# A change to a kernel

A Trainium2 kernel in raw Bass. Each change is traced through the code before it is run; then its result is given, and at the end why.

## The inputs

From the reference program:

~~~python
D_MODEL = 1024
BATCH = 1
SEQ = 256
DEPTH = 2
HEAD_DIM = 64
ATT_WIDTH = D_MODEL // 2
ATT_HEADS = ATT_WIDTH // HEAD_DIM
SG_WIDTH = D_MODEL // 4
SG_GROUPS = 4
SG_GROUP_DIM = SG_WIDTH // SG_GROUPS
CONV_WIDTH = D_MODEL // 4
MIX_WIDTH = ATT_WIDTH + SG_WIDTH + CONV_WIDTH
Q_OFF = 0
K_OFF = Q_OFF + ATT_WIDTH
V_OFF = K_OFF + ATT_WIDTH
SGU_OFF = V_OFF + ATT_WIDTH
SGV_OFF = SGU_OFF + SG_WIDTH
CA_OFF = SGV_OFF + SG_WIDTH
CG_OFF = CA_OFF + CONV_WIDTH
IN_COLS = CG_OFF + CONV_WIDTH
MOBA_BLOCK = 256
MOBA_TOPK = 3
Q_CHUNK = 128
SG_CHUNK = 128
CONV_TAPS = 31
ROPE_THETA = 10000.0
N_EXPERTS = 16
N_EXPERT_GROUPS = 4
EXPERTS_PER_GROUP = N_EXPERTS // N_EXPERT_GROUPS
TOP_K = 2
D_EXPERT = D_MODEL // 2
LN_EPS = 1e-5
NEG = -1e30
DEEPNORM_ALPHA = (2.0 * DEPTH) ** 0.25
DEEPNORM_BETA = (8.0 * DEPTH) ** -0.25
kernel_name = "hymba_moba_gmlp_conformer_grouped_moe"
_drawn_inputs = setup_inputs
def setup_inputs(seed: int = 0) -> dict:
    key = jax.random.key(seed)
    ks = jax.random.split(key, 24)
    f32 = jnp.float32
    nrm = lambda k, shape, sc: jax.random.normal(k, shape, f32) * sc
    gain = lambda k, shape: 1.0 + 0.02 * jax.random.normal(k, shape, f32)
    return {
        "x": jax.random.normal(ks[0], (BATCH, SEQ, D_MODEL), f32),
        "ln_in_g": gain(ks[1], (D_MODEL,)),
        "ln_in_b": nrm(ks[2], (D_MODEL,), 0.02),
        "w_in": nrm(ks[3], (DEPTH, D_MODEL, IN_COLS), D_MODEL ** -0.5),
        "w_out": nrm(ks[4], (DEPTH, MIX_WIDTH, D_MODEL), MIX_WIDTH ** -0.5 * DEEPNORM_BETA),
        "sg_ln_g": gain(ks[5], (DEPTH, SG_WIDTH)),
        "sg_ln_b": nrm(ks[6], (DEPTH, SG_WIDTH), 0.02),
        "sg_w": nrm(ks[7], (DEPTH, SG_GROUPS, SG_CHUNK, SG_CHUNK), SG_CHUNK ** -0.5),
        "sg_b": gain(ks[8], (DEPTH, SG_GROUPS, SG_CHUNK)),
        "conv_w": nrm(ks[9], (DEPTH, CONV_TAPS, CONV_WIDTH), CONV_TAPS ** -0.5),
        "conv_b": nrm(ks[10], (DEPTH, CONV_WIDTH), 0.02),
        "conv_ln_g": gain(ks[11], (DEPTH, CONV_WIDTH)),
        "conv_ln_b": nrm(ks[12], (DEPTH, CONV_WIDTH), 0.02),
        "ln_mix_g": gain(ks[13], (DEPTH, D_MODEL)),
        "ln_mix_b": nrm(ks[14], (DEPTH, D_MODEL), 0.02),
        "w_router": nrm(ks[15], (D_MODEL, N_EXPERTS), D_MODEL ** -0.5),
        "router_bias": nrm(ks[16], (N_EXPERTS,), 0.01),
        "w_gate": nrm(ks[17], (DEPTH, N_EXPERTS, D_MODEL, D_EXPERT), D_MODEL ** -0.5),
        "w_up": nrm(ks[18], (DEPTH, N_EXPERTS, D_MODEL, D_EXPERT), D_MODEL ** -0.5),
        "w_down": nrm(ks[19], (DEPTH, N_EXPERTS, D_EXPERT, D_MODEL), D_EXPERT ** -0.5 * DEEPNORM_BETA),
        "ln_ffn_g": gain(ks[20], (DEPTH, D_MODEL)),
        "ln_ffn_b": nrm(ks[21], (DEPTH, D_MODEL), 0.02),
    }
def setup_inputs(seed=0):
    import zlib
    import numpy as np
    out = dict(_drawn_inputs(seed))
    spreads = {}
    factors = {'sg_ln_g': 14.596,
     'sg_ln_b': 17.202,
     'sg_b': 4.627,
     'conv_b': 3.012,
     'conv_ln_g': 4.413,
     'conv_ln_b': 8.0}
    for name, (base, spread) in spreads.items():
        noise = np.random.default_rng([zlib.crc32(name.encode()), seed]).standard_normal(out[name].shape)
        drawn = base * np.exp(spread * noise) if base else spread * noise
        out[name] = __import__('jax').numpy.asarray(drawn.astype(out[name].dtype))
    for name, factor in factors.items():
        out[name] = (out[name] * factor).astype(out[name].dtype)
    return out
~~~

## The kernel

This version passes the check below. Parts that the changes do not touch are left out, as marked.

~~~python
import math
from contextlib import ExitStack
import numpy as np
import concourse.bass as bass
from concourse import mybir
ALU = mybir.AluOpType
ACT = mybir.ActivationFunctionType
AX_X = mybir.AxisListType.X
F32 = mybir.dt.float32
BF16 = mybir.dt.bfloat16
I32 = mybir.dt.int32
P = 128
SEQ = 256
TB = SEQ // P
D = 1024
KC = D // P
DEPTH = 2
HD = 64
# ... lines 19 to 26 left out
EXPERTS = 16
EGROUPS = 4
PER_GROUP = EXPERTS // EGROUPS
DE = 512
FC = DE // P
PAIRS = EXPERTS // 2
# ... lines 33 to 36 left out
ALPHA = (2.0 * DEPTH) ** 0.25
SCALE = HD ** -0.5
BANK = 512
UNIT = 4096
RING = 8
SLABS = 5 + 2
PAIR_UNITS = 6
LAYER_UNITS = SLABS + PAIR_UNITS * PAIRS
SLAB_COLS = [2048, 0, 512, 1536, 1024]
BODY = 4
# ... lines 47 to 56 stand in the diff
    inv = (10000.0 ** (-np.arange(half, dtype=np.float64) / half)).astype(np.float32)
    ang = np.arange(SEQ, dtype=np.float32)[:, None] * inv[None, :]
    for b in range(TB):
        t[:, T_COS + b * half:T_COS + (b + 1) * half] = np.cos(ang[b * P:(b + 1) * P].astype(np.float64))
        t[:, T_SIN + b * half:T_SIN + (b + 1) * half] = np.sin(ang[b * P:(b + 1) * P].astype(np.float64))
    t[:, T_IOTA:T_IOTA + SLOTS] = np.arange(SLOTS)
# ... lines 63 to 69 stand in the diff
def trunk(nc, x, ln_in_g, ln_in_b, w_in, w_out, sg_ln_g, sg_ln_b, sg_w, sg_b, conv_w, conv_b,
          conv_ln_g, conv_ln_b, ln_mix_g, ln_mix_b, w_router, router_bias, w_gate, w_up, w_down,
          ln_ffn_g, ln_ffn_b, table, out):
    with ExitStack() as ctx:
        def sb(name, shape, dt=F32):
            return ctx.enter_context(nc.sbuf_tensor(name, [P] + shape, dt))
        def sem(name):
            return ctx.enter_context(nc.semaphore(name))
        bank = [ctx.enter_context(nc.psum_tensor(f"bank{i}", [P, BANK], F32)) for i in range(8)]
        ring = sb("ring", [RING, UNIT])
# ... lines 80 to 85 stand in the diff
        uv = sb("uv", [TB, 2 * SG])
        v_rows = mix[:, :, 0:ATT]
# ... lines 88 to 99 stand in the diff
        ones_bf = sb("ones_bf", [P], BF16)
        ident_bf = sb("ident_bf", [P], BF16)
        mask_bf = sb("mask_bf", [2 * P], BF16)
        half_neg = sb("half_neg", [1])
        stats = sb("stats", [TB, 2, 6])
        mv = sb("mv", [TB, 2])
        n_ln = TB + DEPTH * LN_TILES
        var_eps = sb("var_eps", [n_ln])
        rstd = sb("rstd", [n_ln])
# ... lines 109 to 123 left out
        by_cos = [area_b[:, i * 1024:i * 1024 + 512] for i in range(2)]
        by_sin = [area_b[:, i * 1024 + 512:i * 1024 + 1024] for i in range(2)]
        qkT = area_b[:, 0:2048].rearrange("p (i c t) -> p i c t", i=2, c=HEADS // 2)
        probT = area_b[:, :].rearrange("p (g n) -> p g n", g=6)
        xe = area_a[:, 0:1024].rearrange("p (c s) -> p c s", c=KC)
        silu = area_a[:, 1024:1536]
        hid = area_a[:, 1536:2048]
        hidT = area_a[:, 2048:2560].rearrange("p (c s) -> p c s", c=FC)
        y = area_b[:, 0:1024]
# ... lines 133 to 139 stand in the diff
        orders = area_b[:, 0:3 * P]
        cmp = area_b[:, 2048:2048 + 2 * TB * EXPERTS * PER_GROUP].rearrange("p (i n) -> p i n", i=2)
# ... lines 142 to 155 stand in the diff
        casts = sem("casts")
        pool_const = sem("pool_const")
# ... lines 158 to 170 stand in the diff
        glu_ready = sem("glu_ready")
        convT_pe = sem("convT_pe")
# ... lines 173 to 186 left out
        probT_pe = sem("probT_pe")
        probT_ready = sem("probT_ready")
# ... lines 189 to 196 stand in the diff
        before_pe = sem("before_pe")
        routed = sem("routed")
        acc_init = sem("acc_init")
        dve_step = sem("dve_step")
        class Pass:
            def __init__(self, name, used_sem, landed_sems, unit0, used0, pair0, rounds):
# ... lines 203 to 207 left out
                self.used = used_sem
# ... lines 209 to 214 left out
        for l in range(DEPTH):
# ... lines 216 to 221 left out
            passes.append((m, o))
# ... lines 223 to 226 left out
        def bcast_row(ap1d, n):
            return ap1d.rearrange("(a n) -> a n", a=1).to_broadcast([P, n])
        block = ctx.enter_context(nc.Block())
# ... lines 230 to 239 stand in the diff
                sp.dma_start(sgb_rows, sg_b.rearrange("l g t -> (l g) t")).then_inc(setup_in, 16)
# ... lines 241 to 248 stand in the diff
                        sp.dma_start(dst[:, :, i, :],
                                     src.rearrange("(a l) n -> a l n", a=1).to_broadcast([P, DEPTH, SG]))\
                          .then_inc(small_in, 16)
            def load_slab(l, i, n):
                if n >= RING:
                    sp.wait_ge(used, n - RING + 1)
                dst = unit_at(n).rearrange("p (c n) -> p c n", c=KC)
                if i < 5:
                    src = w_in[l].rearrange("(p c) n -> p c n", c=KC)[:, :, SLAB_COLS[i]:SLAB_COLS[i] + BANK]
                else:
                    src = w_out[l].rearrange("(p c) n -> p c n", c=KC)[:, :, (i - 5) * BANK:(i - 4) * BANK]
                sp.dma_start(dst, src).then_inc(landed[n % RING], 16)
            def load_pairs(l, ps, rnd, it):
                for j in range(BODY):
                    first = it * (2 * BODY) + 2 * j
                    for u in range(PAIR_UNITS):
                        k = PAIR_UNITS * j + u
                        turn = rnd * (ITERS * BODY * PAIR_UNITS) + it * (BODY * PAIR_UNITS)
                        sp.wait_ge(ps.used, turn + (ps.used0 + k - RING + 1))
                        half = u // 2 if u < 4 else u - 4
# ... lines 269 to 272 left out
                        src = w[:, bass.ds(first, 2), half * 2048:(half + 1) * 2048]
# ... lines 274 to 276 left out
            for l in range(DEPTH):
# ... lines 278 to 284 left out
                with sp.Fori(0, ITERS) as it:
                    load_pairs(l, main, 0, it)
                sp.wait_ge(routed, l + 1)
                n = sp.value_load(fullest[0:1, l:l + 1], min_val=0, max_val=SEQ)
                with sp.If(n > SLOTS):
                    sp.wait_ge(used, (l + 1) * LAYER_UNITS)
                    sp.sem_inc(more.used, RING)
                    with sp.Fori(0, ROUNDS - 1) as rnd:
                        with sp.Fori(0, ITERS) as it:
# ... lines 294 to 300 stand in the diff
        def _(pe):
            pe.wait_ge(table_in, 16)
            def setup():
                pe.wait_ge(setup_in, 16 * 4)
                pe.wait_ge(sgw_masked, 1)
                nt = DEPTH * TAPS + DEPTH
                for cb in range(CB):
                    pe.transpose(bank[3][:, cb * nt:(cb + 1) * nt], taps_rows[:, cb * P:(cb + 1) * P],
                                 ident[0:nt, 0:nt])
                pe.transpose(bank[3][:, 256:256 + DEPTH * GROUPS], sgb_rows,
                             ident[0:DEPTH * GROUPS, 0:DEPTH * GROUPS]).then_inc(setup_pe, 1)
                for n in range(DEPTH * GROUPS):
# ... lines 313 to 327 stand in the diff
                for c in range(KC):
                    mm = pe.matmul(dst[:, :], xT[:, c, b * P:(b + 1) * P], w[:, c, :],
                                   start=c == 0, stop=c == KC - 1)
                if b == TB - 1:
                    mm.then_inc(used, 1)
# ... lines 333 to 336 left out
            def experts(l, ps, rnd, it):
                s = ps.s
                pairs_before = rnd * PAIRS + it * BODY
                def nth(name, j, k=1, per=1):
                    pe.wait_ge(s[name], pairs_before * per + ((ps.pair0 + j) * per + k))
# ... lines 342 to 346 left out
                def gather(j):
                    nth("pick", j, 1, 2)
                    for c in range(KC):
                        for b in range(TB):
                            mm = pe.matmul(bank[c // 4][:, (c % 4) * P:(c % 4 + 1) * P], h[:, b, c::KC],
                                           pick[:, b, :], start=b == 0, stop=b == TB - 1)
                        if c % 4 == 3:
                            mm.then_inc(s["gathered"], 1)
                    nth("pick", j, 2, 2)
                    if j >= 2:
                        nth("added", j - 2, 3, 4)
                    elif j == 1:
                        nth("back", 0)
                    for b in range(TB):
# ... lines 361 to 368 stand in the diff
                                k = 4 * (u // 2) + c
                                mm = pe.matmul(bank[2 + u % 2][e * SLOTS:(e + 1) * SLOTS, :],
                                               xe[:, k, e * SLOTS:(e + 1) * SLOTS], w[:, e, c, :],
                                               start=k == 0, stop=k == KC - 1)
# ... lines 373 to 382 stand in the diff
                    for u in range(2):
                        w = landed_unit(PAIR_UNITS * j + 4 + u).rearrange("p (e c n) -> p e c n", e=2, c=2)
                        for n in range(2):
                            for c in range(2):
                                for e in range(2):
                                    k = 2 * u + c
                                    mm = pe.matmul(bank[5 + n][e * SLOTS:(e + 1) * SLOTS, :],
                                                   hidT[:, k, e * SLOTS:(e + 1) * SLOTS],
                                                   w[:, e, c, n * BANK:(n + 1) * BANK],
                                                   start=k == 0, stop=k == FC - 1)
                        mm.then_inc(ps.used, 1)
                def combine(j):
                    nth("y", j, 2, 2)
# ... lines 396 to 401 stand in the diff
                                       y[:, n * BANK:(n + 1) * BANK], start=True, stop=True)
                        mm.then_inc(s["comb"], 1)
                gather(0)
                for j in range(BODY):
# ... lines 406 to 423 stand in the diff
                    for c in range(KC):
                        mm = pe.matmul(bank[4 + k // 2][:, (k % 2) * SEQ:(k % 2 + 1) * SEQ],
                                       w[:, c, k * P:(k + 1) * P], xT[:, c, :], start=c == 0, stop=c == KC - 1)
                mm.then_inc(used, 1)
# ... lines 428 to 510 left out
                                       v_rows[:, kb, hd * HD:(hd + 1) * HD], start=kb == 0, stop=kb == 1)
                mm.then_inc(pv_pe, 1)
# ... lines 513 to 538 stand in the diff
                pe.matmul(bank[5][:, 0:16], before_bf[:, :], mask_row[:, 0, :], start=True, stop=True)
                pe.matmul(bank[5][:, 16:32], ones_bf[:, :], mask_row[:, 0, :], start=True, stop=False)
                pe.matmul(bank[5][:, 16:32], before_bf[:, :], mask_row[:, 1, :], start=False, stop=True)
                pe.matmul(bank[5][:, 32:48], ones_bf[:, :], mask_row[:, 0, :], start=True, stop=False)
# ... lines 543 to 548 stand in the diff
                n = pe.value_load(fullest[0:1, l:l + 1], min_val=0, max_val=SEQ)
                with pe.If(n > SLOTS):
                    with pe.Fori(0, ROUNDS - 1) as rnd:
                        with pe.Fori(0, ITERS) as it:
# ... lines 553 to 562 stand in the diff
                    act.activation(xT[:, 0:4, b * P:(b + 1) * P],
                                   bank[2 * b][:, :].rearrange("p (c t) -> p c t", c=4), ACT.Copy).then_inc(tr_act, 1)
            def experts(l, ps, rnd, it):
                s = ps.s
                pairs_before = rnd * PAIRS + it * BODY
                units_before = pairs_before * PAIR_UNITS
                def nth(name, j, k=1, per=1):
                    act.wait_ge(s[name], pairs_before * per + ((ps.pair0 + j) * per + k))
                def tokens(j):
                    for half in range(2):
                        nth("gathered", j, half + 1, 2)
                        act.activation(xe[:, 4 * half:4 * half + 4, :],
                                       bank[half][:, :].rearrange("p (c s) -> p c s", c=4), ACT.Copy)\
                           .then_inc(s["xe"], 1)
                    nth("pick_t", j)
                    act.activation(back[j % 2], bank[7][:, 0:SEQ].rearrange("p (b t) -> p b t", b=TB), ACT.Copy)\
                       .then_inc(s["back"], 1)
                tokens(0)
                for j in range(BODY):
                    act.wait_ge(ps.used, units_before + (ps.used0 + PAIR_UNITS * j + 4))
                    act.activation(silu, bank[2][:, :], ACT.Silu).then_inc(s["silu"], 1)
                    if j < BODY - 1:
                        tokens(j + 1)
                    act.wait_ge(ps.used, units_before + (ps.used0 + PAIR_UNITS * (j + 1)))
# ... lines 587 to 598 stand in the diff
                for b in range(TB):
                    act.activation(uv[:, b, :], bank[6 + b][:, :], ACT.Gelu_apprx_tanh).then_inc(gelu_ready, 1)
                for b in range(TB):
                    act.wait_ge(qkT_pe, 4 * l + 2 * b + 1)
                    act.activation(qkT[:, 0, :, b * P:(b + 1) * P],
                                   bank[b][:, :].rearrange("p (c t) -> p c t", c=4), ACT.Copy).then_inc(qkT_act, 1)
                act.wait_ge(v0_pe, l + 1)
                act.activation(v_rows[:, 0, :], bank[4][:, :], ACT.Copy).then_inc(v_ready, 1)
                for qb in range(TB):
                    act.wait_ge(max_ready, TB * l + qb + 1)
                    for hd in range(HEADS):
                        if qb == 0:
                            src, dst = bank[6 + hd % 2][:, (hd // 2) * P:(hd // 2 + 1) * P], prob0[:, hd, :]
                        else:
                            src = bank[2 * (hd // 4) + hd % 2][:, (hd // 2 % 2) * SEQ:(hd // 2 % 2 + 1) * SEQ]
                            dst = prob1[:, hd, :]
                        act.activation(dst, src, ACT.Exp, bias=neg_max[:, qb, hd:hd + 1], scale=SCALE,
                                       accum_out=row_sum[:, qb, hd:hd + 1]).then_inc(exp_done, 1)
# ... lines 617 to 629 stand in the diff
                act.wait_ge(routed, l + 1)
                n = act.value_load(fullest[0:1, l:l + 1], min_val=0, max_val=SEQ)
# ... lines 632 to 636 left out
        def _(pool):
            norms = [0]
            def inverse_deviations(n):
                for _ in range(n):
                    i = norms[0]
                    norms[0] += 1
                    pool.wait_ge(ln_var, i + 1)
                    pool.tensor_tensor(rstd[:, i:i + 1], var_eps[:, i:i + 1], half_neg[:, :], ALU.pow)\
                        .then_inc(ln_rstd, 1)
# ... lines 646 to 657 stand in the diff
                    a = by_cos[b].rearrange("p (h x d) -> p h x d", h=HEADS, x=2)
                    s = by_sin[b].rearrange("p (h x d) -> p h x d", h=HEADS, x=2)
                    o = qk_rows[:, b, i * ATT:(i + 1) * ATT].rearrange("p (h x d) -> p h x d", h=HEADS, x=2)
# ... lines 661 to 672 stand in the diff
        @block.vector
        def _(dve):
            steps = [0]
            def step(ins):
                steps[0] += 1
                ins.then_inc(dve_step, 1)
# ... lines 679 to 691 stand in the diff
            def norm_apply(i, src, dst, b, gain, shift, signal):
                step(dve.scalar_tensor_tensor(out=dst, in0=src, scalar=mv[:, b, 0:1], in1=gain,
                                              op0=ALU.subtract, op1=ALU.mult))
# ... lines 695 to 706 stand in the diff
                    dve.tensor_copy(xT[:, 4:8, b * P:(b + 1) * P],
                                    bank[2 * b + 1][:, :].rearrange("p (c t) -> p c t", c=4)).then_inc(tr_dve, 1)
            def rotary_products(l, i):
                for b in range(TB):
                    src = bank[2 * i + b][:, :].rearrange("p (h d) -> p h d", d=HD // 2)
                    if i == 1:
                        dve.wait_ge(rot_done, 2 * TB * l + b + 1)
                    for t0, dst in ((T_COS, by_cos[b]), (T_SIN, by_sin[b])):
                        angle = tab[:, t0 + b * 32:t0 + (b + 1) * 32].unsqueeze(1).to_broadcast([P, 16, 32])
                        ins = dve.tensor_tensor(dst.rearrange("p (h d) -> p h d", d=HD // 2), src, angle, ALU.mult)
                    ins.then_inc(rot_products, 1)
            def routing(l):
# ... lines 719 to 756 left out
                for b in range(TB):
                    ins = dve.scalar_tensor_tensor(out=numbered[:, b, :], in0=bank[5][:, b * 16:(b + 1) * 16], scalar=1.0,
# ... lines 759 to 766 left out
            def experts(l, ps, rnd, it):
# ... lines 768 to 770 left out
                def nth(name, j, k=1, per=1):
                    dve.wait_ge(s[name], pairs_before * per + ((ps.pair0 + j) * per + k))
# ... lines 773 to 788 left out
                def add_back(j):
                    for k in range(4):
                        b, n = k // 2, k % 2
                        nth("comb", j, k + 1, 4)
                        a = acc[:, b, n * BANK:(n + 1) * BANK]
                        dve.tensor_tensor(a, a, bank[(7, 4)[k % 2]][:, :], ALU.add).then_inc(s["added"], 1)
                picks(0)
                for j in range(BODY):
                    if j < BODY - 1:
                        picks(j + 1)
                    nth("silu", j)
                    dve.tensor_tensor(hid, silu, bank[3][:, :], ALU.mult).then_inc(s["hid"], 1)
# ... lines 801 to 814 stand in the diff
                    dve.tensor_copy(tapsT[:, :, :], bank[3][:, 0:CB * nt].rearrange("p (c k) -> p c k", c=CB))
                    dve.tensor_copy(sgbT[:, :], bank[3][:, 256:256 + DEPTH * GROUPS])
                    for n in range(DEPTH):
# ... lines 818 to 828 stand in the diff
                        tap = tapsT[:, cb, l * TAPS + k:l * TAPS + k + 1]
                        src = glu[:, cb, k:k + SEQ]
                        if k == 0:
                            ins = dve.tensor_scalar(conv[:, cb, :], src, tap,
                                                    tapsT[:, cb, DEPTH * TAPS + l:DEPTH * TAPS + l + 1], ALU.mult, ALU.add)
                        else:
                            dve.wait_ge(conv_step, CB * TAPS * l + n - 1)
                            ins = dve.scalar_tensor_tensor(out=conv[:, cb, :], in0=src, scalar=tap,
                                                           in1=conv[:, cb, :], op0=ALU.mult, op1=ALU.add)
                        ins.then_inc(conv_step, 1)
                if l == 0:
                    dve.wait_ge(small_in, 16 * 7)
                    dve.tensor_copy(before_bf[:, :], orders[:, 0:P]).then_inc(casts, 1)
                    dve.tensor_copy(ident_bf[:, :], ident).then_inc(casts, 1)
                    dve.tensor_copy(mask_bf[:, :], orders[:, P:3 * P]).then_inc(casts, 1)
                    dve.wait_ge(casts, 3)
                dve.wait_ge(used, l * LAYER_UNITS + 2)
                rotary_products(l, 0)
                dve.wait_ge(used, l * LAYER_UNITS + 3)
# ... lines 848 to 858 left out
                for qb in range(TB):
                    for i in range((2, 4)[qb]):
                        dve.wait_ge(scores_pe, 6 * l + 2 * qb + i + 1)
                        if qb == 0:
                            src = bank[6 + i][:, :].rearrange("p (h k) -> p h k", h=4)
                            dst = row_max[:, 0, i::2]
                        else:
                            src = bank[i][:, :].rearrange("p (h k) -> p h k", h=2)
                            dst = row_max[:, 1, 4 * (i // 2) + i % 2:4 * (i // 2) + i % 2 + 3:2]
                        ins = dve.tensor_reduce(dst, src, AX_X, ALU.max)
                    step(ins)
                    dve.tensor_scalar(neg_max[:, qb, :], row_max[:, qb, :], -SCALE, None, ALU.mult).then_inc(max_ready, 1)
                dve.wait_ge(spatial_pe, l + 1)
                for b in range(TB):
                    for g in range(GROUPS):
                        ins = dve.scalar_tensor_tensor(
# ... lines 875 to 878 left out
                ins.then_inc(sg_out, 1)
# ... lines 880 to 882 left out
                step(dve.reciprocal(row_inv[:, :, :], row_sum[:, :, :]))
                dve.wait_ge(pv_pe, TB * (l + 1))
                for qb in range(TB):
                    dve.tensor_tensor(mix[:, qb, 0:ATT].rearrange("p (h d) -> p h d", h=HEADS),
                                      bank[4 + qb][:, :].rearrange("p (h d) -> p h d", h=HEADS),
# ... lines 888 to 906 stand in the diff
                with dve.Fori(0, ITERS) as it:
                    experts(l, main, 0, it)
                n = dve.value_load(fullest[0:1, l:l + 1], min_val=0, max_val=SEQ)
                with dve.If(n > SLOTS):
                    with dve.Fori(0, ROUNDS - 1) as rnd:
                        dve.tensor_scalar(slot[:, :, :, :], slot[:, :, :, :], -float(SLOTS), None, ALU.add)\
# ... lines 913 to 920 stand in the diff
def kernel(**inputs):
# ... lines 922 to 925 left out
    for name in _ORDER:
        a = np.ascontiguousarray(inputs[name])
        arrays[f"in_{name}"] = a
        args.append(nc.dram_tensor(f"in_{name}", a.shape, mybir.dt.from_np(a.dtype), kind="ExternalInput").ap())
    arrays["in_table"] = constants()
    args.append(nc.dram_tensor("in_table", (P, T_COLS), F32, kind="ExternalInput").ap())
    args.append(nc.dram_tensor("out_0", (1, SEQ, D), F32, kind="ExternalOutput").ap())
# ... lines 933 to 935 left out
~~~

## The check

Each version is built for the chip and then run in the instruction-level simulator with its race detector on. The run must end, and the outputs must be finite and agree with the reference within bounds. A version can fail by a data race, a semaphore race, a deadlock, NaN or inf, wrong values, a read of memory that it has not written, or a refusal by the build. The simulator fills memory that was never written with NaN and refuses most reads of bytes that still belong to an earlier tile.

## Change 1, to the kernel above

~~~diff
--- before.py
+++ after.py
@@ -47,10 +47,10 @@
 TURNS = BODY * PAIR_UNITS // RING
 ITERS = PAIRS // BODY
 assert BODY * PAIR_UNITS % RING == 0
-T_COS, T_SIN, T_IOTA, T_TIE, T_FOLD, T_ID, T_BEFORE, T_MASK = 0, 64, 128, 192, 208, 224, 352, 480
+T_COS, T_SIN, T_IOTA, T_TIE, T_ID, T_BEFORE, T_MASK = 0, 64, 128, 192, 208, 336, 464
 T_COLS = T_MASK + 256
 LN_TILES = 4 * TB
-ZERO_COLS = 512
+COL_NORMS = 2 * DEPTH
 def constants():
     t = np.zeros((P, T_COLS), np.float32)
     half = HD // 2
@@ -63,7 +63,6 @@
     t[:, T_TIE:T_TIE + 16] = (np.arange(4)[None, :] < np.arange(4)[:, None]).reshape(-1)
     r = np.arange(P)
     t[:, T_ID:T_ID + P] = r[:, None] == r[None, :]
-    t[:, T_FOLD:T_FOLD + EXPERTS] = r[:, None] % 32 == np.arange(EXPERTS)[None, :]
     t[:, T_BEFORE:T_BEFORE + P] = r[:, None] < r[None, :]
     t[:, T_MASK + P:T_MASK + 2 * P] = np.where(r[None, :] > r[:, None], np.float32(NEG), np.float32(0))
     return t
@@ -80,6 +79,7 @@
         h = sb("h", [TB, D])
         xT = sb("xT", [KC, SEQ])
         mix = sb("mix", [TB, D])
+        normal = mix
         acc = mix
         area_a = sb("area_a", [3072])
         area_b = sb("area_b", [3072])
@@ -88,12 +88,13 @@
         glu = sb("glu", [CB, PAD + SEQ])
         conv = mix[:, 0, 0:CB * SEQ].rearrange("p (c t) -> p c t", c=CB)
         ln_par = sb("ln_par", [2, D])
+        col_par = sb("col_par", [COL_NORMS, 2, KC])
         sg_ln = sb("sg_ln", [DEPTH, 2, SG])
         cv_ln = sb("cv_ln", [DEPTH, 2, CV])
         sgwT = sb("sgwT", [DEPTH, GROUPS, P])
         sgbT = sb("sgbT", [DEPTH * GROUPS])
         tapsT = sb("tapsT", [CB, DEPTH * TAPS + DEPTH])
-        w_rt = sb("w_rt", [KC, 32])
+        w_rt = sb("w_rt", [KC, EXPERTS])
         r_bias = sb("r_bias", [EXPERTS])
         tab = sb("tab", [T_BEFORE])
         before_bf = sb("before_bf", [P], BF16)
@@ -133,7 +134,6 @@
         back = [area_b[:, 1024 + 256 * i:1280 + 256 * i].rearrange("p (b t) -> p b t", b=TB) for i in range(2)]
         pick = area_b[:, 1536:1792].rearrange("p (b s) -> p b s", b=TB)
         pick_w = area_b[:, 1792:2048].rearrange("p (b s) -> p b s", b=TB)
-        parts = area_b[:, 0:SEQ]
         sgw_rows = area_a[:, 0:1024].rearrange("p (n s) -> p n s", n=DEPTH * GROUPS)
         taps_rows = area_a[0:DEPTH * TAPS + DEPTH, 1024:1280]
         sgb_rows = area_a[0:DEPTH * GROUPS, 1280:1408]
@@ -142,14 +142,14 @@
         rt_e, score, biased, rank, sel = (
             area_b[:, 2304 + 32 * i:2336 + 32 * i].rearrange("p (b e) -> p b e", b=TB) for i in range(5))
         ident = tab[:, T_ID:T_ID + P]
-        fold = tab[:, T_FOLD:T_FOLD + EXPERTS]
         iota = tab[:, T_IOTA:T_IOTA + SLOTS]
         tie = tab[:, T_TIE:T_TIE + 16].rearrange("p (i j) -> p i j", i=4)
-        x_in = sem("x_in")
+        x_in = [sem(f"x_in{b}") for b in range(TB)]
         table_in = sem("table_in")
         setup_in = sem("setup_in")
         small_in = sem("small_in")
         par_in = sem("par_in")
+        col_par_in = sem("col_par_in")
         out_done = sem("out_done")
         landed = [sem(f"landed{i}") for i in range(RING)]
         used = sem("used")
@@ -158,13 +158,16 @@
         sgw_masked = sem("sgw_masked")
         setup_pe = sem("setup_pe")
         setup_copied = sem("setup_copied")
+        norm_ready = sem("norm_ready")
         h_ready = sem("h_ready")
+        result_ready = sem("result_ready")
         ln_var = sem("ln_var")
         ln_rstd = sem("ln_rstd")
         tr_pe = sem("tr_pe")
         tr_act = sem("tr_act")
         tr_dve = sem("tr_dve")
         sig_ready = sem("sig_ready")
+        gain_step = sem("gain_step")
         gelu_ready = sem("gelu_ready")
         sgv_ready = sem("sgv_ready")
         conv_step = sem("conv_step")
@@ -189,8 +192,6 @@
         pv_pe = sem("pv_pe")
         att_out = sem("att_out")
         proj_pe = sem("proj_pe")
-        parts_pe = sem("parts_pe")
-        parts_copied = sem("parts_copied")
         router_pe = sem("router_pe")
         router_exp = sem("router_exp")
         mask_ready = sem("mask_ready")
@@ -230,10 +231,13 @@
         @block.sync
         def _(sp):
             for b in range(TB):
-                sp.dma_start(h[:, b, :], x[0, b * P:(b + 1) * P, :]).then_inc(x_in, 16)
+                sp.dma_start(h[:, b, :], x[0, b * P:(b + 1) * P, :]).then_inc(x_in[b], 16)
             sp.dma_start(tab[:, :], table[:, 0:T_BEFORE]).then_inc(table_in, 16)
-            sp.dma_start(ln_par[:, 0, :], bcast_row(ln_in_g, D)).then_inc(par_in, 16)
-            sp.dma_start(ln_par[:, 1, :], bcast_row(ln_in_b, D)).then_inc(par_in, 16)
+            for i, (src_in, src_mix, src_ffn) in enumerate(((ln_in_g, ln_mix_g, ln_ffn_g), (ln_in_b, ln_mix_b, ln_ffn_b))):
+                sp.dma_start(col_par[:, 0, i, :], src_in.rearrange("(p c) -> p c", c=KC)).then_inc(col_par_in, 16)
+                sp.dma_start(col_par[:, 1::2, i, :], src_mix.rearrange("l (p c) -> p l c", c=KC)).then_inc(col_par_in, 16)
+                sp.dma_start(col_par[:, 2::2, i, :], src_ffn[0:DEPTH - 1].rearrange("l (p c) -> p l c", c=KC))\
+                  .then_inc(col_par_in, 16)
             def load_setup():
                 sp.dma_start(taps_rows[0:DEPTH * TAPS, :], conv_w.rearrange("l k c -> (l k) c")).then_inc(setup_in, 16)
                 sp.dma_start(taps_rows[DEPTH * TAPS:, :], conv_b).then_inc(setup_in, 16)
@@ -241,8 +245,9 @@
                 sp.dma_start(sgw_rows, sg_w.rearrange("l g t s -> t (l g) s")).then_inc(setup_in, 16)
             def load_small():
                 sp.dma_start(orders, table[:, T_BEFORE:T_COLS]).then_inc(small_in, 16)
-                sp.wait_ge(pool_const, 4)
-                sp.dma_start(w_rt[:, :, 0:EXPERTS], w_router.rearrange("(p c) n -> p c n", c=KC)).then_inc(small_in, 16)
+                sp.dma_start(ln_par[:, 0, :], bcast_row(ln_in_g, D)).then_inc(par_in, 16)
+                sp.dma_start(ln_par[:, 1, :], bcast_row(ln_in_b, D)).then_inc(par_in, 16)
+                sp.dma_start(w_rt[:, :, :], w_router.rearrange("(p c) n -> p c n", c=KC)).then_inc(small_in, 16)
                 sp.dma_start(r_bias[:, :], bcast_row(router_bias, EXPERTS)).then_inc(small_in, 16)
                 for dst, g, s in ((sg_ln, sg_ln_g, sg_ln_b), (cv_ln, conv_ln_g, conv_ln_b)):
                     for i, src in enumerate((g, s)):
@@ -294,7 +299,7 @@
                             load_pairs(l, more, rnd, it)
                     sp.wait_ge(more.used, RING + (ROUNDS - 1) * PAIRS * PAIR_UNITS)
             for b in range(TB):
-                sp.wait_ge(h_ready, 2 * TB * DEPTH + b + 1)
+                sp.wait_ge(result_ready, b + 1)
                 sp.dma_start(out[0, b * P:(b + 1) * P, :], h[:, b, :]).then_inc(out_done, 16)
             sp.wait_ge(out_done, 16 * TB)
         @block.tensor
@@ -313,15 +318,15 @@
                     mm = pe.transpose(bank[6 + n // 4][:, (n % 4) * P:(n % 4 + 1) * P], sgw_rows[:, n, :], ident)
                     if n % 4 == 3:
                         mm.then_inc(setup_pe, 1)
-            def turn(src, b, stage):
+            def turn(src, b):
                 for half in range(2):
                     dst = bank[2 * b + half]
                     for c in range(4):
                         mm = pe.transpose(dst[:, c * P:(c + 1) * P], src[:, b, 4 * half + c::KC], ident)
                     mm.then_inc(tr_pe, 1)
-            def wait_xT(stage):
-                pe.wait_ge(tr_act, 2 * (stage + 1))
-                pe.wait_ge(tr_dve, 2 * (stage + 1))
+            def wait_xT(stage, b):
+                pe.wait_ge(tr_act, TB * stage + b + 1)
+                pe.wait_ge(tr_dve, TB * stage + b + 1)
             def block_slab(n, b, dst):
                 wait_unit(pe, n)
                 w = unit_at(n).rearrange("p (c n) -> p c n", c=KC)
@@ -361,8 +366,9 @@
                         mm = pe.transpose(bank[7][:, b * P:(b + 1) * P], pick_w[:, b, :], ident)
                     mm.then_inc(s["pick_t"], 1)
                 def gate_up(j):
-                    nth("xe", j, 2, 2)
                     for u in range(4):
+                        if u % 2 == 0:
+                            nth("xe", j, u // 2 + 1, 2)
                         w = landed_unit(PAIR_UNITS * j + u).rearrange("p (e c n) -> p e c n", e=2, c=4)
                         for c in range(4):
                             for e in range(2):
@@ -373,10 +379,8 @@
                         mm.then_inc(ps.used, 1)
                 def turn_hid(j):
                     nth("hid", j)
-                    if j >= 1:
-                        nth("added", j - 1, 4, 4)
                     for c in range(FC):
-                        mm = pe.transpose(bank[4][:, c * P:(c + 1) * P], hid[:, c::FC], ident)
+                        mm = pe.transpose(bank[2][:, c * P:(c + 1) * P], hid[:, c::FC], ident)
                     mm.then_inc(s["hid_t"], 1)
                 def down(j):
                     nth("hidT", j)
@@ -396,6 +400,8 @@
                     nth("back", min(j + 1, BODY - 1))
                     for k in range(4):
                         b, n = k // 2, k % 2
+                        if k == 1 and j:
+                            nth("added", j - 1, 4, 4)
                         if k >= 2:
                             nth("added", j, k - 1, 4)
                         mm = pe.matmul(bank[(7, 4)[k % 2]][:, :], back[j % 2][:, b, :],
@@ -406,18 +412,20 @@
                     gate_up(j)
                     if j:
                         combine(j - 1)
-                    if j < BODY - 1:
+                    elif j < BODY - 1:
                         gather(j + 1)
                     turn_hid(j)
+                    if j and j < BODY - 1:
+                        gather(j + 1)
                     down(j)
                 combine(BODY - 1)
                 nth("added", BODY - 1, 4, 4)
             for l in range(DEPTH):
                 u0 = l * LAYER_UNITS
                 for b in range(TB):
-                    pe.wait_ge(h_ready, 2 * TB * l + b + 1)
-                    turn(h, b, 3 * l)
-                wait_xT(3 * l)
+                    pe.wait_ge(norm_ready, 2 * TB * l + b + 1)
+                    turn(normal, b)
+                wait_xT(3 * l, TB - 1)
                 wait_unit(pe, u0)
                 w = unit_at(u0).rearrange("p (c n) -> p c n", c=KC)
                 for k in (2, 3, 0, 1):
@@ -513,26 +521,22 @@
                 pe.wait_ge(conv_out, l + 1)
                 for b in range(TB):
                     pe.wait_ge(att_out, TB * l + b + 1)
-                    turn(mix, b, 3 * l + 1)
-                wait_xT(3 * l + 1)
-                for b in range(TB):
+                    turn(mix, b)
+                for b in range(TB):
+                    wait_xT(3 * l + 1, b)
                     for n in range(2):
                         mm = block_slab(u0 + 5 + n, b, bank[4 + 2 * b + n])
-                    if b == 0:
-                        mm.then_inc(proj_pe, 1)
-                for b in range(TB):
-                    pe.wait_ge(h_ready, 2 * TB * l + TB + b + 1)
-                    turn(h, b, 3 * l + 2)
-                wait_xT(3 * l + 2)
-                for c in range(KC):
-                    g = slice(32 * (c % 4), 32 * (c % 4 + 1))
-                    mm = pe.matmul(bank[6][g, 0:SEQ], w_rt[:, c, :], xT[:, c, :], start=c < 4, stop=c >= 4,
-                                   tile_position=(0, 32 * (c % 4)))
-                mm.then_inc(parts_pe, 1)
-                pe.wait_ge(parts_copied, l + 1)
-                for b in range(TB):
-                    mm = pe.matmul(bank[4][:, b * EXPERTS:(b + 1) * EXPERTS], parts[:, b * P:(b + 1) * P], fold,
-                                   start=True, stop=True)
+                        if b == 0:
+                            mm.then_inc(proj_pe, 1)
+                for b in range(TB):
+                    pe.wait_ge(norm_ready, 2 * TB * l + TB + b + 1)
+                    turn(normal, b)
+                    wait_xT(3 * l + 2, b)
+                    if l == 0 and b == 0:
+                        pe.wait_ge(small_in, 16 * 7)
+                    for c in range(KC):
+                        mm = pe.matmul(bank[4][:, b * EXPERTS:(b + 1) * EXPERTS], xT[:, c, b * P:(b + 1) * P],
+                                       w_rt[:, c, :], start=c == 0, stop=c == KC - 1)
                 mm.then_inc(router_pe, 1)
                 pe.wait_ge(mask_ready, l + 1)
                 pe.wait_ge(casts, 3)
@@ -543,6 +547,7 @@
                 pe.matmul(bank[5][:, 32:48], ones_bf[:, :], mask_row[:, 1, :], start=False, stop=True)\
                   .then_inc(before_pe, 1)
                 main, more = passes[l]
+                pe.wait_ge(h_ready, 2 * TB * (l + 1))
                 with pe.Fori(0, ITERS) as it:
                     experts(l, main, 0, it)
                 pe.wait_ge(routed, l + 1)
@@ -553,10 +558,17 @@
                             experts(l, more, rnd, it)
         @block.scalar
         def _(act):
-            def next_params(n, gain, shift, free_after):
+            def next_params(gain, shift, free_after):
                 act.wait_ge(h_ready, free_after)
                 act.dma_start(ln_par[:, 0, :], bcast_row(gain, D)).then_inc(par_in, 16)
                 act.dma_start(ln_par[:, 1, :], bcast_row(shift, D)).then_inc(par_in, 16)
+            def scaled_columns(stage, norm):
+                for b in range(TB):
+                    act.wait_ge(tr_pe, 4 * stage + 2 * b + 1)
+                    for c in range(4):
+                        ins = act.activation(xT[:, c, b * P:(b + 1) * P], bank[2 * b][:, c * P:(c + 1) * P], ACT.Identity,
+                                             scale=col_par[:, norm, 0, c:c + 1], bias=col_par[:, norm, 1, c:c + 1])
+                    ins.then_inc(tr_act, 1)
             def copy_columns(stage):
                 for b in range(TB):
                     act.wait_ge(tr_pe, 4 * stage + 2 * b + 1)
@@ -587,12 +599,13 @@
                     for n in range(2):
                         act.activation(y[:, n * BANK:(n + 1) * BANK], bank[5 + n][:, :], ACT.Copy)\
                            .then_inc(s["y"], 1)
+            act.wait_ge(col_par_in, 16 * 6)
             for l in range(DEPTH):
-                next_params(2 * l + 1, ln_mix_g[l], ln_mix_b[l], 2 * TB * l + TB)
-                copy_columns(3 * l)
+                scaled_columns(3 * l, 2 * l)
                 act.wait_ge(used, l * LAYER_UNITS + 1)
                 act.activation(conv_sig, bank[5][:, :].rearrange("p (c t) -> p c t", c=CB), ACT.Sigmoid)\
                    .then_inc(sig_ready, 1)
+                next_params(ln_mix_g[l], ln_mix_b[l], 2 * TB * l + TB)
                 act.wait_ge(conv_ln_done, TB * (l + 1))
                 act.activation(mix[:, :, ATT + SG:D], mix[:, :, ATT + SG:D], ACT.Silu).then_inc(conv_out, 1)
                 act.wait_ge(used, l * LAYER_UNITS + 4)
@@ -617,13 +630,11 @@
                 act.wait_ge(used, l * LAYER_UNITS + 5)
                 act.activation(v_rows[:, 1, :], bank[5][:, :], ACT.Copy).then_inc(v_ready, 1)
                 copy_columns(3 * l + 1)
-                copy_columns(3 * l + 2)
-                next_params(2 * l + 2, ln_ffn_g[l], ln_ffn_b[l], 2 * TB * l + 2 * TB)
-                act.wait_ge(parts_pe, l + 1)
-                act.activation(parts, bank[6][:, 0:SEQ], ACT.Copy).then_inc(parts_copied, 1)
+                scaled_columns(3 * l + 2, 2 * l + 1)
                 act.wait_ge(router_pe, l + 1)
                 act.activation(rt_e[:, :, :], bank[4][:, 0:TB * EXPERTS].rearrange("p (b e) -> p b e", b=TB),
                                ACT.Exp, scale=-1.0).then_inc(router_exp, 1)
+                next_params(ln_ffn_g[l], ln_ffn_b[l], 2 * TB * l + 2 * TB)
                 main, more = passes[l]
                 with act.Fori(0, ITERS) as it:
                     experts(l, main, 0, it)
@@ -646,12 +657,19 @@
             pool.memset(half_neg[:, :], -0.5).then_inc(pool_const, 1)
             pool.memset(ones_bf[:, :], 1.0).then_inc(pool_const, 1)
             pool.memset(glu[:, :, 0:PAD], 0.0).then_inc(pool_const, 1)
-            pool.memset(w_rt[:, :, :], 0.0).then_inc(pool_const, 1)
-            pool.wait_ge(pool_const, 4)
+            pool.wait_ge(pool_const, 3)
             inverse_deviations(TB)
             pool.wait_ge(setup_in, 16 * 4)
             pool.affine_select(out=sgw_rows, in_=sgw_rows, compare_op=ALU.is_ge, fill=0.0, base=0,
                                pattern=[[0, DEPTH * GROUPS], [-1, P]], channel_multiplier=1).then_inc(sgw_masked, 1)
+            products = [0]
+            def gain_and_shift(b, first):
+                pool.wait_ge(norm_ready, first + b + 1)
+                pool.wait_ge(par_in, 32 * (first // TB + 1))
+                pool.tensor_tensor(h[:, b, :], normal[:, b, :], ln_par[:, 0, :], ALU.mult).then_inc(gain_step, 1)
+                products[0] += 1
+                pool.wait_ge(gain_step, products[0])
+                pool.tensor_tensor(h[:, b, :], h[:, b, :], ln_par[:, 1, :], ALU.add).then_inc(h_ready, 1)
             def rotate(l, i):
                 for b in range(TB):
                     pool.wait_ge(rot_products, 2 * TB * l + 2 * i + b + 1)
@@ -661,12 +679,17 @@
                     pool.tensor_tensor(o[:, :, 0, :], a[:, :, 0, :], s[:, :, 1, :], ALU.subtract)
                     pool.tensor_tensor(o[:, :, 1, :], a[:, :, 1, :], s[:, :, 0, :], ALU.add).then_inc(rot_done, 1)
             for l in range(DEPTH):
+                for b in range(TB):
+                    gain_and_shift(b, 2 * TB * l)
                 rotate(l, 0)
                 rotate(l, 1)
                 inverse_deviations(TB)
                 inverse_deviations(TB)
-                inverse_deviations(TB)
-                for b in range(TB):
+                for b in range(TB):
+                    inverse_deviations(1)
+                    gain_and_shift(b, 2 * TB * l + TB)
+                for b in range(TB):
+                    pool.wait_ge(tr_pe, 4 * (3 * l + 2) + 2 * b + 2)
                     pool.wait_ge(h_ready, 2 * TB * l + TB + b + 1)
                     pool.tensor_scalar(acc[:, b, :], h[:, b, :], ALPHA, 1.0, ALU.mult, ALU.mult).then_inc(acc_init, 1)
                 inverse_deviations(TB)
@@ -679,13 +702,15 @@
                 dve.wait_ge(dve_step, steps[0])
             norms = [0]
             def norm_stats(src, b, width):
-                i = norms[0]
-                norms[0] += 1
                 parts = max(1, width // BANK)
                 w = width // parts
                 for k in range(parts):
                     ins = dve.bn_stats(stats[:, b, k, :], src[:, k * w:(k + 1) * w])
                 step(ins)
+                return norm_variance(b, parts)
+            def norm_variance(b, parts):
+                i = norms[0]
+                norms[0] += 1
                 step(dve.bn_aggr(mv[:, b, :], stats[:, b, 0:parts, :]))
                 dve.tensor_scalar(var_eps[:, i:i + 1], mv[:, b, 1:2], EPS, None, ALU.add).then_inc(ln_var, 1)
                 return i
@@ -695,12 +720,22 @@
                 dve.wait_ge(ln_rstd, i + 1)
                 dve.scalar_tensor_tensor(out=dst, in0=dst, scalar=rstd[:, i:i + 1], in1=shift,
                                          op0=ALU.mult, op1=ALU.add).then_inc(signal, 1)
-            def layer_norm(src, dst, b, gain, shift, width, signal):
-                norm_apply(norm_stats(src, b, width), src, dst, b, gain, shift, signal)
+            def norm_center(i, src, b):
+                dve.wait_ge(ln_rstd, i + 1)
+                dve.tensor_scalar(normal[:, b, :], src, mv[:, b, 0:1], rstd[:, i:i + 1], ALU.subtract, ALU.mult)\
+                   .then_inc(norm_ready, 1)
             def layer_norms(src, dst, gain, shift, width, signal):
                 i = [norm_stats(src(b), b, width) for b in range(TB)]
                 for b in range(TB):
                     norm_apply(i[b], src(b), dst(b), b, gain, shift, signal)
+            def scaled_columns(stage, norm):
+                for b in range(TB):
+                    dve.wait_ge(tr_pe, 4 * stage + 2 * b + 2)
+                    for c in range(4):
+                        ins = dve.tensor_scalar(xT[:, 4 + c, b * P:(b + 1) * P], bank[2 * b + 1][:, c * P:(c + 1) * P],
+                                                col_par[:, norm, 0, 4 + c:5 + c], col_par[:, norm, 1, 4 + c:5 + c],
+                                                ALU.mult, ALU.add)
+                    ins.then_inc(tr_dve, 1)
             def copy_columns(stage):
                 for b in range(TB):
                     dve.wait_ge(tr_pe, 4 * stage + 2 * b + 2)
@@ -801,14 +836,18 @@
                     if j:
                         add_back(j - 1)
                     nth("hid_t", j)
-                    dve.tensor_copy(hidT, bank[4][:, :].rearrange("p (c s) -> p c s", c=FC)).then_inc(s["hidT"], 1)
+                    dve.tensor_copy(hidT, bank[2][:, :].rearrange("p (c s) -> p c s", c=FC)).then_inc(s["hidT"], 1)
                 add_back(BODY - 1)
                 nth("added", BODY - 1, 4, 4)
-            dve.wait_ge(x_in, 16 * TB)
-            dve.wait_ge(par_in, 32)
-            layer_norms(lambda b: h[:, b, :], lambda b: h[:, b, :], ln_par[:, 0, :], ln_par[:, 1, :], D, h_ready)
+            x_norm = []
+            for b in range(TB):
+                dve.wait_ge(x_in[b], 16)
+                x_norm.append(norm_stats(h[:, b, :], b, D))
+            for b in range(TB):
+                norm_center(x_norm[b], h[:, b, :], b)
+            dve.wait_ge(col_par_in, 16 * 6)
             for l in range(DEPTH):
-                copy_columns(3 * l)
+                scaled_columns(3 * l, 2 * l)
                 if l == 0:
                     dve.wait_ge(setup_pe, DEPTH + 1)
                     nt = DEPTH * TAPS + DEPTH
@@ -818,11 +857,12 @@
                         ins = dve.tensor_copy(sgwT[:, n, :, :], bank[6 + n][:, :].rearrange("p (g t) -> p g t", g=GROUPS))
                     ins.then_inc(setup_copied, 1)
                     dve.wait_ge(setup_copied, 1)
-                    dve.wait_ge(pool_const, 4)
+                    dve.wait_ge(pool_const, 3)
                 dve.wait_ge(sig_ready, l + 1)
                 dve.tensor_tensor(glu[:, :, PAD:PAD + SEQ], bank[4][:, :].rearrange("p (c t) -> p c t", c=CB),
                                   conv_sig, ALU.mult).then_inc(glu_ready, 1)
                 dve.wait_ge(glu_ready, l + 1)
+                dve.wait_ge(h_ready, 2 * TB * l + TB)
                 for k in range(TAPS):
                     for cb in range(CB):
                         n = CB * k + cb
@@ -888,19 +928,19 @@
                                       row_inv[:, qb, :].unsqueeze(2).to_broadcast([P, HEADS, HD]), ALU.mult)\
                        .then_inc(att_out, 1)
                 copy_columns(3 * l + 1)
-                dve.wait_ge(par_in, 32 * (2 * l + 2))
-                for b in range(TB):
-                    if b == 0:
-                        dve.wait_ge(proj_pe, l + 1)
-                    else:
-                        dve.wait_ge(used, l * LAYER_UNITS + 7)
+                for b in range(TB):
                     for n in range(2):
-                        ins = dve.scalar_tensor_tensor(out=h[:, b, n * BANK:(n + 1) * BANK],
-                                                       in0=h[:, b, n * BANK:(n + 1) * BANK], scalar=ALPHA,
-                                                       in1=bank[4 + 2 * b + n][:, :], op0=ALU.mult, op1=ALU.add)
+                        if b == 0:
+                            dve.wait_ge(proj_pe, 2 * l + n + 1)
+                        else:
+                            dve.wait_ge(used, l * LAYER_UNITS + 6 + n)
+                        half = h[:, b, n * BANK:(n + 1) * BANK]
+                        step(dve.scalar_tensor_tensor(out=half, in0=half, scalar=ALPHA,
+                                                      in1=bank[4 + 2 * b + n][:, :], op0=ALU.mult, op1=ALU.add))
+                        ins = dve.bn_stats(stats[:, b, n, :], half)
                     step(ins)
-                    layer_norm(h[:, b, :], h[:, b, :], b, ln_par[:, 0, :], ln_par[:, 1, :], D, h_ready)
-                copy_columns(3 * l + 2)
+                    norm_center(norm_variance(b, 2), h[:, b, :], b)
+                scaled_columns(3 * l + 2, 2 * l + 1)
                 routing(l)
                 dve.wait_ge(acc_init, TB * (l + 1))
                 main, more = passes[l]
@@ -913,8 +953,14 @@
                            .then_inc(more.s["renumber"], 1)
                         with dve.Fori(0, ITERS) as it:
                             experts(l, more, rnd, it)
-                dve.wait_ge(par_in, 32 * (2 * l + 3))
-                layer_norms(lambda b: acc[:, b, :], lambda b: h[:, b, :], ln_par[:, 0, :], ln_par[:, 1, :], D, h_ready)
+                if l < DEPTH - 1:
+                    norm = [norm_stats(acc[:, b, :], b, D) for b in range(TB)]
+                    for b in range(TB):
+                        norm_center(norm[b], acc[:, b, :], b)
+                else:
+                    dve.wait_ge(par_in, 32 * (2 * l + 3))
+                    layer_norms(lambda b: acc[:, b, :], lambda b: h[:, b, :], ln_par[:, 0, :], ln_par[:, 1, :], D,
+                                result_ready)
 _ORDER = ["x", "ln_in_g", "ln_in_b", "w_in", "w_out", "sg_ln_g", "sg_ln_b", "sg_w", "sg_b", "conv_w", "conv_b",
           "conv_ln_g", "conv_ln_b", "ln_mix_g", "ln_mix_b", "w_router", "router_bias", "w_gate", "w_up", "w_down",
           "ln_ffn_g", "ln_ffn_b"]
~~~

### Trace

1. The diff, hunk by hunk:
   - Table offsets drop T_FOLD, and `COL_NORMS` is 4.
   - `normal = mix` is a third alias beside `acc`. `col_par` is new and `w_rt` narrows to 16 columns.
   - `parts` and `fold` go. `x_in` is split per block. `col_par_in`, `norm_ready`, `result_ready` and `gain_step` are new semaphores, and `parts_pe` and `parts_copied` go.
   - SP loads `col_par`, moves the `ln_in` rows into `load_small`, drops the `pool_const` wait there, and stores on `result_ready`.
   - PE: `turn` and `wait_xT` work per block, `gate_up` waits per half, hid transposes move from bank 4 to bank 2, and `gather` moves. `proj_pe` counts two per layer, the router uses plain matmuls into bank 4, and `h_ready` is waited before the experts.
   - ACT and DVE gain `scaled_columns`. Pool gains `gain_and_shift` and a `tr_pe` wait before `acc`.
   - DVE gains `norm_center`, residual by halves, and a new layer end.

2. Table and layouts. T_ID 208 to 336, T_BEFORE 336 to 464, T_MASK 464 to 720. `orders` has 384 columns and 720-336 = 384. `col_par` adds 256 bytes, `w_rt` frees 512, and `tab` frees 64, so space shrinks.

3. Does `col_par` match the transposed columns? `turn` takes `4 * half + c::KC`, so partition p of chunk c holds feature 8p+c. `"(p c) -> p c"` puts feature 8p+c at [p,c]. Slot 0 is ln_in, `1::2` gives slots 1 and 3 to mix 0 and 1, and `2::2` gives slot 2 to ffn 0. Uses are `2 * l` (0, 2) and `2 * l + 1` (1, 3), which agree. Six DMAs give 96, and both readers wait `16 * 6`. Scale and bias as [P,1] pointers fit ScalarE; two fp32 pointer scalars fit VectorE.

4. Counts of `norm_ready`: x gives 1,2, mix of layer 0 gives 3,4, end of layer 0 gives 5,6, mix of layer 1 gives 7,8. PE and Pool wait `2 * TB * l + b + 1` (1,2 then 5,6) and `2 * TB * l + TB + b + 1` (3,4 then 7,8). `h_ready` follows one for one, incremented by Pool alone.

5. Can `ln_par` be overwritten early, or `par_in` be met by the wrong DMA? Pool waits 32, 64, 96, 128. SP supplies the first 32. ACT issues the next pair only after `h_ready` 2, 4, 6, 8, by which time Pool has finished its reads. The final norm waits `32 * (2 * l + 3)` = 160 at l=1, and ACT has issued five pairs by then. Both questions close there.

6. Startup cycle? Pool needs `setup_in` 64 and `par_in` 32 from SP; DVE needs `h_ready` 2 before the conv. `load_small` now has no wait. Its call site is left out, but DVE's `small_in, 16 * 7` must be satisfiable before rotary, and the first seven slabs pass without a `used` wait. No cycle appears. `pool_const` now reaches 3 by `half_neg`, `ones_bf`, `glu`, and both printed waits ask for 3.

7. The riskiest alias: `normal` is `mix`, with `conv` inside it. In layer l, PE transposes `normal` and Pool multiplies from it. DVE's conv write comes after `scaled_columns` saw `tr_pe` up to the last half of both blocks, and after `dve.wait_ge(h_ready, 2 * TB * l + TB)`. ACT's writes to `mix` come after `next_params`, which waits the same `h_ready`. `v_rows` also waits `v0_pe`, later on PE. Closed on all three engines.

8. Second use: `norm_center` overwrites `mix[:, b]` while PE might still transpose `mix`. DVE first passes `proj_pe` or `used`, incremented by projection matmuls issued after both turns; TensorE matmuls complete in program order, as the Trainium skill's TensorE page states. Then Pool writes `acc`, the same bytes. `pool.wait_ge(tr_pe, 4 * (3 * l + 2) + 2 * b + 2)` covers PE's reads, and the `h_ready` wait covers Pool's own.

9. At the layer end `norm_center` has `acc` as source and destination, element for element. Pool then writes `h`; PE's last reads of `h` precede the `comb` that DVE's `added` waited for.

10. The residual: `proj_pe` waits are 1,2 for l=0 and 3,4 for l=1, matching two increments per layer. Slab 5 and 6 of b=1 raise `used` to 6 and 7 past the base, as `6 + n` expects. `step` orders the residual before `bn_stats`. For n=0 the `bn_stats` itself is not counted, but the counted n=1 `bn_stats` follows it on VectorE's strict FIFO, the shape `norm_stats` also has. Before writing `h`, DVE already holds `h_ready` from the conv.

11. Norm order: x takes indices 0,1, then each layer takes eight. Pool runs 2, then 2+2, one per block interleaved, then 2. Could the interleave deadlock? DVE block 0 waits Pool's rstd, and Pool then waits `norm_ready` from DVE. DVE block 1 waits `used`, which PE raises without Pool. PE's router for block 0 waits `tr_dve`, which comes after DVE's block 1; that needs only Pool and the finished projection. It moves.

12. Router: out [128 tokens,16] from `xT[:, c, block]` and `w_rt[:, c, :]`, contraction 128. Bank 4's projection was consumed before `norm_ready`. Block 1's start clears bits over the bank, but block 0's group is closed and its data stays, per the Trainium skill's PSUM page. DVE may read banks 6 and 7 meanwhile, a different pair. ACT reads only after `router_pe`. `w_rt` is covered by `small_in, 16 * 7`: orders, w_rt, r_bias and four norm rows make seven.

13. `xT` and banks 0 to 3 at the mix stage: `wait_xT(3 * l + 1, b)` for both blocks precedes the next `turn`, so copies are done. Stage counts `TB * stage + b + 1` match one `tr_act` and one `tr_dve` per block.

14. Expert pass, PE order: gather0; gate0, gather1, turn0, down0; gate1, combine0, turn1, gather2, down1; gate2, combine1, turn2, gather3, down2; gate3, combine2, turn3, down3; combine3. Bank 2: `turn_hid(j)` follows `hid` j, which follows `silu` j, so ACT has read the gate. `gate_up(j+1)` follows `down(j)`, which waited `hidT`, so DVE has read the transposes.

15. Bank 4 lost its wait in `turn_hid`; the new `if k == 1 and j` wait on `added` j-1, 4 guards its reuse. At j=0 the previous trip ended with `added` 4. Bank 7: gather2 waits `added` 0,3 after combine0; combine1 waits `back` 2, from gather2 already issued. Banks 0 and 1: `gate_up` still waits both `xe` halves before the next gather.

16. Deadlock in the moved gather? gather2 needs `pick` 2 and `added` 0,3. DVE at j=1 does picks(2), hid1, add_back(0), all of whose inputs PE or ACT gave earlier. ACT's tokens(2) comes after silu1, which frees hid1 and turn1. At j=2 picks(3) depends on gather2, issued before down1. The internals of `picks` are left out; its dependence on gather j-1 is all that the order must serve. Trip two starts with everything added.

17. Store: `result_ready` 1,2 after the last `h` writes. PE waits `h_ready` 4 or 8 before the gathers.

18. Weighing: no printed line leaves a fault. The riskiest new access is the `normal`/`conv`/`acc` sharing, closed by the `h_ready` wait before the taps and the `tr_pe` wait before `acc`. Remaining risk lies in left-out lines and in rounding near a routing tie. The forecast is a pass.

Verdict before the run: it passes the check (chance of passing: 84 in 100).

### Result

The version passed the check.

## Why change 1 passed

A near version failed with a semaphore race:

~~~text
SemaphoreRace: DVE (I-3986) waits for semaphore $100 x_in >= 16, which can be met by SP (I-52) (incremented it to 16) and also by SP (I-53) (incremented it to 32): on hardware the wait may pass after either.
~~~

From that version to this one:

~~~diff
--- before.py
+++ after.py
@@ -145,5 +145,5 @@
         iota = tab[:, T_IOTA:T_IOTA + SLOTS]
         tie = tab[:, T_TIE:T_TIE + 16].rearrange("p (i j) -> p i j", i=4)
-        x_in = sem("x_in")
+        x_in = [sem(f"x_in{b}") for b in range(TB)]
         table_in = sem("table_in")
         setup_in = sem("setup_in")
@@ -232,5 +232,5 @@
         def _(sp):
             for b in range(TB):
-                sp.dma_start(h[:, b, :], x[0, b * P:(b + 1) * P, :]).then_inc(x_in, 16)
+                sp.dma_start(h[:, b, :], x[0, b * P:(b + 1) * P, :]).then_inc(x_in[b], 16)
             sp.dma_start(tab[:, :], table[:, 0:T_BEFORE]).then_inc(table_in, 16)
             for i, (src_in, src_mix, src_ffn) in enumerate(((ln_in_g, ln_mix_g, ln_ffn_g), (ln_in_b, ln_mix_b, ln_ffn_b))):
@@ -842,5 +842,5 @@
             x_norm = []
             for b in range(TB):
-                dve.wait_ge(x_in, 16 * (b + 1))
+                dve.wait_ge(x_in[b], 16)
                 x_norm.append(norm_stats(h[:, b, :], b, D))
             for b in range(TB):
~~~

It holds because the two loads of `x` no longer share a counter. Change 1 starts the statistics of block 0 while block 1 may still be in flight. Each load does `.then_inc(x_in[b], 16)` and DVE does `dve.wait_ge(x_in[b], 16)`, so only block b's own DMA can meet the wait before `norm_stats(h[:, b, :], b, D)` reads those bytes.

The near version kept one `x_in` and waited `16 * (b + 1)`. Its message says that DVE's wait for 16 can be met by SP I-52 or by I-53, the two iterations of the `h[:, b, :]` load, which alone increment `x_in`. DVE could then read block 0 before it had landed.

The rule comes from the message. The Trainium skill's DMA page agrees: two DMAs in flight on one semaphore can fill each other's count, and it advises one semaphore per in-flight slot. The kernel before change 1 shared the semaphore safely, because `dve.wait_ge(x_in, 16 * TB)` needs both full increments.

The wide sharing of `mix` holds in this run through `dve.wait_ge(h_ready, 2 * TB * l + TB)` before the taps and Pool's `tr_pe` wait before `acc`.

On a chip. No chip run of this version is shown, and a pass in the simulator leaves that open.

The trace in hindsight. The forecast was right, resting mainly on steps 7, 8 and 15, whose waits are in the code. The near version's fault was not tested: step 1 notes "`x_in` is split per block" and no later step asks which DMA can meet each wait. Step 5 asks that question of `par_in` alone.

Step 12 is false in "DVE may read banks 6 and 7 meanwhile". PE's block 0 router first waits `tr_dve`, and DVE's `scaled_columns(3 * l + 2, 2 * l + 1)` follows its whole residual loop, so those reads are done, as step 11 had found.

Step 5 is false in "ACT has issued five pairs by then". ACT calls `next_params` twice per layer, so it issues four pairs, and SP's pair in `load_small` is the fifth; the total of 160 that the final norm waits for is right.

Step 6 relied on the unprinted call site of `load_small`, and step 16 on the unprinted body of `picks`. The pass settles both doubts for the simulator.

To carry over. When a change replaces one wait for all of several DMAs with a wait per DMA, check that each DMA has its own semaphore, or that each increment a wait does not count is ordered after that wait or after the increments it counts, since otherwise a partial count on a shared one can be met by the wrong transfer.
